# A change to a kernel

A Trainium2 kernel in Tile. Each change is traced through the code before it is run; then its result is given, and at the end why.

## The inputs

From the reference program:

~~~python
D_MODEL = 1024
BATCH = 1
SEQ = 1024
DEPTH = 2
DEC_BATCH = 8
DEC_SEQ = 16
PAST_LEN = 256
CHUNK = 64
Q_BLOCK = 128
D_POOL = D_MODEL // 2
POOL_WINDOWS = (2, 4, 8, 16)
N_POOL_GROUPS = 4
POOL_GROUP = D_POOL // N_POOL_GROUPS
POOL_HIST = max(POOL_WINDOWS) - 1
N_HEADS = 8
HEAD_DIM = 64
QK_DIM = 2 * HEAD_DIM
V_DIM = 2 * HEAD_DIM
Q_WIDTH = N_HEADS * QK_DIM
D_ATT = N_HEADS * V_DIM
ROPE_THETA = 10000.0
LN_EPS = 1e-5
RMS_EPS = 1e-5
ALPHA = (2 * DEPTH) ** 0.25
BETA = (8 * DEPTH) ** -0.25
IN_WIDTHS = (D_POOL, D_POOL, Q_WIDTH, Q_WIDTH, D_ATT, D_ATT, D_MODEL, D_MODEL)
IN_SPLITS = tuple(int(s) for s in np.cumsum(IN_WIDTHS)[:-1])
D_IN = sum(IN_WIDTHS)
kernel_name = "pool_diffattn_deepnorm_stream_step"
_drawn_inputs = setup_inputs
def setup_inputs(seed: int = 0) -> dict:
    key = jax.random.key(seed)
    ks = jax.random.split(key, 20)
    f32 = jnp.float32
    nrm = lambda k, shp: jax.random.normal(k, shp, f32)
    return {
        'x_prompt': nrm(ks[0], (BATCH, SEQ, D_MODEL)),
        'x_sample': nrm(ks[1], (DEC_BATCH, DEC_SEQ, D_MODEL)),
        'cache_k': nrm(ks[2], (DEPTH, DEC_BATCH, PAST_LEN, N_HEADS, QK_DIM)),
        'cache_v': nrm(ks[3], (DEPTH, DEC_BATCH, PAST_LEN, N_HEADS, V_DIM)),
        'state_pool': nrm(ks[4], (DEPTH, DEC_BATCH, POOL_HIST, D_POOL)),
        'ln_in_g': 1.0 + 0.02 * nrm(ks[5], (D_MODEL,)),
        'ln_in_b': 0.02 * nrm(ks[6], (D_MODEL,)),
        'w_in': nrm(ks[7], (DEPTH, D_MODEL, D_IN)) * D_MODEL ** -0.5,
        'w_pool': nrm(ks[8], (DEPTH, N_POOL_GROUPS, POOL_GROUP, POOL_GROUP)) * POOL_GROUP ** -0.5,
        'pool_scale': 1.0 + 0.02 * nrm(ks[9], (DEPTH, D_POOL)),
        'lambda_qk': 0.1 * nrm(ks[10], (DEPTH, 4, HEAD_DIM)),
        'subln_w': 1.0 + 0.02 * nrm(ks[11], (DEPTH, V_DIM)),
        'w_a': nrm(ks[12], (DEPTH, D_POOL, D_MODEL)) * (D_POOL ** -0.5) * BETA,
        'w_b': nrm(ks[13], (DEPTH, D_ATT, D_MODEL)) * (D_ATT ** -0.5) * BETA,
        'w_o': nrm(ks[14], (DEPTH, D_MODEL, D_MODEL)) * (D_MODEL ** -0.5) * BETA,
        'ln_g': 1.0 + 0.02 * nrm(ks[15], (DEPTH, D_MODEL)),
        'ln_b': 0.02 * nrm(ks[16], (DEPTH, D_MODEL)),
    }
def setup_inputs(seed=0):
    import zlib
    import numpy as np
    out = dict(_drawn_inputs(seed))
    spreads = {}
    factors = {'state_pool': 4.568,
     'ln_in_g': 2.679,
     'pool_scale': 23.392,
     'lambda_qk': 8.0,
     'subln_w': 54.395,
     'ln_in_b': 3.227}
    for name, (base, spread) in spreads.items():
        noise = np.random.default_rng([zlib.crc32(name.encode()), seed]).standard_normal(out[name].shape)
        drawn = base * np.exp(spread * noise) if base else spread * noise
        out[name] = __import__('jax').numpy.asarray(drawn.astype(out[name].dtype))
    for name, factor in factors.items():
        out[name] = (out[name] * factor).astype(out[name].dtype)
    return out
~~~

## The kernel

This version passes the check below. Parts that the changes do not touch are left out, as marked.

~~~python
import math
from contextlib import ExitStack
import numpy as np
import concourse.bass as bass
import concourse.tile as tile
from concourse import mybir
from concourse.masks import make_identity
from concourse._compat import with_exitstack
F32 = mybir.dt.float32
F32R = mybir.dt.float32r
AF = mybir.ActivationFunctionType
ALU = mybir.AluOpType
AX = mybir.AxisListType
P = 128
D = 1024
SEQ = 1024
DEPTH = 2
DB = 8
DS = 16
PAST = 256
T = SEQ + DB * DS
NT = T // P
NG = 3
GW = T // NG
H = 8
KD = D // P
HIST = 15
WINDOWS = (2, 4, 8, 16)
LN_EPS = 1e-5
RMS_EPS = 1e-5
ALPHA = (2 * DEPTH) ** 0.25
NEG = -1.0e30
# ... lines 33 to 38 stand in the diff
    nc = tc.nc
    V, S, G, PE = nc.vector, nc.scalar, nc.gpsimd, nc.tensor
    dma = nc.sync.dma_start
    const = ctx.enter_context(tc.tile_pool(name="const", bufs=1))
    small = ctx.enter_context(tc.tile_pool(name="small", bufs=3))
    xp = ctx.enter_context(tc.tile_pool(name="xp", bufs=1))
    wp = ctx.enter_context(tc.tile_pool(name="wp", bufs=1))
    dram = ctx.enter_context(tc.tile_pool(name="dram", bufs=1, space=bass.MemoryType.DRAM))
    psum = ctx.enter_context(tc.tile_pool(name="psum", bufs=1, space=bass.MemoryType.PSUM))
    def dr(name, shape):
        return dram.tile(shape, F32, tag=name, name=name)
    def bank(tag):
        return psum.tile([P, 512], F32, tag=tag, name="ps_" + tag, bufs=2 if tag == "tr" else 1)
    turn = [0]
    def ps_any():
        turn[0] += 1
        return bank(("lin", "tr", "o", "tr")[turn[0] % 4])
    def ps_two():
        return psum.tile([P, 2, 512], F32, tag="two", name="ps_two", bufs=2)
    pending = []
    def later(n, fn):
        pending.append([n, fn])
    def tick():
        due = []
        for e in pending:
            e[0] -= 1
            if e[0] <= 0:
                due.append(e)
        for e in due:
            pending.remove(e)
            e[1]()
    def flush():
        while pending:
            pending.pop(0)[1]()
    ident = const.tile([P, P], F32, name="ident")
# ... lines 74 to 81 left out
    G.memset(azt, 0.0)
    plan = []
    for l in range(DEPTH):
        for i in range(16):
            plan.append((a["wt"][l, U_Q + 2 * (i // 4) + (i % 2) + (U_K - U_Q if i % 4 >= 2 else 0)], KD, P))
        for u in range(2):
            for i in range(4):
                plan.append((a["wv"][l, u, i], 2, 512))
        for g in range(4):
            plan.append((a["wt"][l, U_PX + g], KD, P))
            plan.append((a["wt"][l, U_PG + g], KD, P))
        for d in range(KD):
            plan.append((a["wt"][l, U_GA + d], KD, P))
# ... lines 95 to 100 stand in the diff
        for u in range(2):
            for i in range(4):
                plan.append((a["wo"][l, u, i], 2, 512))
    class Weights:
        def __init__(self):
            self.staged = {}
            self.ready = {}
            self.nload = 0
            self.nsplit = 0
# ... lines 110 to 115 stand in the diff
                st = wp.tile([P, 1024], F32, tag="ws", name="ws", bufs=NS)
                dma(st[:, :k * n], src)
# ... lines 118 to 131 stand in the diff
                self.ready[i] = (hi[:, :c].rearrange("p (k n) -> p k n", k=k),
                                 lo[:, :c].rearrange("p (k n) -> p k n", k=k))
                self.nsplit += 1
                later(1, lambda: self.load(len(plan)))
        def get(self):
            i = self.nget
            self.nget += 1
# ... lines 139 to 144 stand in the diff
        wh, wl = w
        for k in range(nk):
            yield lambda k=k: (
                PE.matmul(ps, wh[:, k, :], xh[:, k, :], start=(k == 0), stop=False),
                PE.matmul(ps, wh[:, k, :], xl[:, k, :], start=False, stop=False),
                PE.matmul(ps, wl[:, k, :], xh[:, k, :], start=False, stop=(k == nk - 1)))
    def tmm(*args, **kw):
        for f in tmm_steps(*args, **kw):
            f()
    def nmm(ps, pieces, lh, ll, kp=2):
        n = len(pieces)
        for i, (wh, wl) in enumerate(pieces):
            for j in range(kp):
                k = kp * i + j
                PE.matmul(ps, lh(k), wh[:, j, :], start=(k == 0), stop=False)
                PE.matmul(ps, lh(k), wl[:, j, :], start=False, stop=False)
                PE.matmul(ps, ll(k), wh[:, j, :], start=False, stop=(k == n * kp - 1))
    def x_slot(g, which):
        return xp.tile([P, KD, GW], F32R, tag=f"x{g}{which}", name=f"x{g}{which}")
    def to_T(xn, t, xT):
        g, o = divmod(t, 3)
        if xT[0][g] is None:
            xT[0][g] = x_slot(g, "h")
            xT[1][g] = x_slot(g, "l")
        ps = ps_two()
        for b in range(2):
            for j in range(4):
                k = 4 * b + j
                PE.transpose(ps[:, b, j * P:(j + 1) * P], xn[:, k * P:(k + 1) * P], ident)
            hi = xT[0][g][:, 4 * b:4 * b + 4, o * P:(o + 1) * P]
            lo = xT[1][g][:, 4 * b:4 * b + 4, o * P:(o + 1) * P]
            src = ps[:, b, :].rearrange("p (j t) -> p j t", j=4)
            S.copy(hi, src)
            V.tensor_tensor(out=lo, in0=src, in1=hi.bitcast(F32), op=ALU.subtract)
    def ln_scale(stats):
        mv = small.tile([P, 2], F32, tag="mv", name="mv")
        V.bn_aggr(out=mv, in_=stats)
        ve = small.tile([P, 1], F32, tag="ve", name="ve")
        V.tensor_scalar(out=ve, in0=mv[:, 1:2], scalar1=LN_EPS, scalar2=None, op0=ALU.add)
# ... lines 184 to 200 stand in the diff
        return t
    x_d = [dr("x_d0", [T, D]), dr("x_d1", [T, D])]
    ctx.enter_context(tc.manual_schedule())
    def open_a1a(l):
        c = ctx.enter_context(ExitStack())
        return c, c.enter_context(tc.tile_pool(name=f"a1a_{l}", bufs=1, reuse_waits="tile"))
# ... lines 207 to 227 stand in the diff
    dma(cmask, a["cmask"])
# ... lines 229 to 259 stand in the diff
        ap_ctx, ap = opened or open_a1a(l)
        opened = None
        cos = ap.tile([P, T], F32, name="cos")
        sin = ap.tile([P, T], F32, name="sin")
        def rope_chunk(hp, kind, w1, w2, g):
            sc = (0.125, 1.0)[kind]
            c0 = g * GW
            ps = ps_two()
            p1, p2 = ps[:, 0, :GW], ps[:, 1, :GW]
            tmm(p1, w1, xh[g], xl[g])
            tmm(p2, w2, xh[g], xl[g])
            cg, sg = cos[:, c0:c0 + GW], sin[:, c0:c0 + GW]
            tt = [ap.tile([P, GW], F32, tag=f"rt{j}", name=f"rt{j}", bufs=2) for j in range(4)]
            def evac():
                for j, (pp, cc) in enumerate(((p1, cg), (p1, sg), (p2, cg), (p2, sg))):
                    V.scalar_tensor_tensor(out=tt[j], in0=pp, scalar=sc, in1=cc, op0=ALU.mult, op1=ALU.mult)
                G.tensor_tensor(out=tt[0], in0=tt[0], in1=tt[3], op=ALU.subtract)
                G.tensor_tensor(out=tt[2], in0=tt[2], in1=tt[1], op=ALU.add)
                dst = q_d if kind == 0 else kT
# ... lines 279 to 281 left out
                later(1, store)
            return evac
        def rope_pair():
            return W.get()[1], W.get()[1]
        if l == 0:
            W.fill()
        pq, pk = rope_pair(), rope_pair()
        first = True
        for g, what in ((0, "qk"), (1, "qk"), (2, "qk")):
            if l == 0:
                entry_upto(3 * g + 2)
            if first:
                dma(cos, a["cos"])
                dma(sin, a["sin"])
                first = False
            for kind, pr in ((0, pq), (1, pk)):
                ev = rope_chunk(0, kind, *pr, g)
                if g == 2:
# ... lines 300 to 308 stand in the diff
                for g in range(NG):
                    ev = rope_chunk(hp, kind, *pr, g)
                    if g == 2:
                        W.free(2)
                    ev()
                    tick()
        for u in range(2):
            pieces = [W.get()[1] for _ in range(4)]
            for t in range(NT):
                g, o = divmod(t, 3)
                ps = ps_any()
                nmm(ps, pieces, lambda k: xh[g][:, k, o * P:(o + 1) * P],
                    lambda k: xl[g][:, k, o * P:(o + 1) * P])
                if t == NT - 1:
                    W.free(4)
                vs = ap.tile([P, 512], F32, tag="vs", name="vs", bufs=2)
                S.copy(vs, ps)
                later(1, lambda t=t, u=u, vs=vs: dma(v_o[t * P:(t + 1) * P, u * 512:(u + 1) * 512], vs))
# ... lines 327 to 330 left out
        ap = ap_ctx.enter_context(tc.tile_pool(name=f"a1b_{l}", bufs=1, reuse_waits="tile"))
        lq = ap.tile([P, 4, 64], F32, tag="lq", name="lq")
        dma(lq.rearrange("p a b -> p (a b)"), a["lam"][l].to_broadcast([P, 256]))
        subc = small.tile([P, 1], F32, tag="subc", name="subc", bufs=2)
# ... lines 335 to 369 left out
        for pg in range(4):
# ... lines 371 to 392 left out
            while sh < win:
                nxt = ap.tile([P, XW], F32, tag=f"s{sh % 3}", name="sw")
                lo = 2 * sh - 1
# ... lines 396 to 400 left out
            w2 = W.get()[1]
            for g in range(NG):
                ps = ps_any()
                tmm(ps[:, :GW], w2, xh[g], xl[g])
                if g == 2:
                    W.free()
                sl = sg[:, g * GW:(g + 1) * GW]
                S.activation(out=sl, in_=ps[:, :GW], func=AF.Tanh, scale=0.5)
                V.scalar_tensor_tensor(out=sl, in0=sl, scalar=1.0, in1=ps[:, :GW], op0=ALU.add, op1=ALU.mult)
                tick()
            dma(a["o_hp"][l, pg * P:(pg + 1) * P, :], u[:, UW - HIST:UW])
            dma(a["o_hs"][l, pg * P:(pg + 1) * P], us[:, :, DS:])
            V.tensor_tensor(out=cur[:, HIST:HIST + win - 1], in0=cur[:, HIST:HIST + win - 1],
                            in1=cfix[:, pg, :win - 1], op=ALU.mult)
            V.scalar_tensor_tensor(out=pl[:, :SEQ], in0=cur[:, HIST:UW], scalar=1.0 / win, in1=u[:, HIST:UW],
                                   op0=ALU.mult, op1=ALU.subtract)
            V.scalar_tensor_tensor(out=pl[:, SEQ:].rearrange("p (b s) -> p b s", b=DB),
                                   in0=cur[:, UW:].rearrange("p (b s) -> p b s", b=DB)[:, :, HIST:],
                                   scalar=1.0 / win, in1=us[:, :, HIST:], op0=ALU.mult, op1=ALU.subtract)
            todo_pool = (pg, pl, wpl, sg)
        for d in range(KD):
            w1 = W.get()[1]
            ths = []
            for g in range(NG):
                ps = ps_any()
                tmm(ps[:, :GW], w1, xh[g], xl[g])
                if g == 2:
                    W.free()
                th = ap.tile([P, GW], F32, tag="th", name="th", bufs=4)
                S.activation(out=th, in_=ps[:, :GW], func=AF.Tanh, scale=0.5)
                ths.append(th)
                tick()
                if d == 0 and g == 1:
                    pool_mm(*todo_pool)
            w2 = W.get()[1]
            for g in range(NG):
                c = slice(g * GW, (g + 1) * GW)
                ps = ps_any()
                tmm(ps[:, :GW], w2, yah[:, :, c], yal[:, :, c], nk=4)
                if g == 2:
                    W.free()
                V.scalar_tensor_tensor(out=ths[g], in0=ths[g], scalar=1.0, in1=ps[:, :GW], op0=ALU.add, op1=ALU.mult)
                later(2, lambda d=d, c=c, m=ths[g]: dma(mt_d[d, :, 1, c], m))
                tick()
        flush()
        ap_ctx.close()
        ap_ctx = ctx.enter_context(ExitStack())
# ... lines 448 to 453 stand in the diff
                steps = list(tmm_steps(ps[:, :GW], w, xh[g], xl[g]))
                for i, f in enumerate(steps):
                    f()
                    if i in (2, 5):
                        yield
                if free:
                    W.free()
                th = ap.tile([P, GW], F32, tag="th", name="th", bufs=3)
                S.activation(out=th, in_=ps[:, :GW], func=AF.Tanh, scale=0.5)
# ... lines 463 to 472 stand in the diff
                for g in range(NG):
                    yield from unit_chunk(kind, d, w, g, g == NG - 1)
            ws = [(kind, d, W.get()[1]) for kind, d in order[-tail:]]
            for g in range(NG):
                for kind, d, w in ws:
                    yield from unit_chunk(kind, d, w, g, g == NG - 1)
                groups_done.append(g)
        groups_done = []
        heads = [dict() for _ in range(H + 1)]
        ITEMS = [0, 1, 2, 3, "d", 4, 5, 6, 7]
        def prep_load(h, m):
# ... lines 484 to 506 stand in the diff
            dma(vt, v_o[:SEQ, h * P:(h + 1) * P].rearrange("(b p) v -> p b v", p=P))
            heads[h]["vt"] = vt
        def load_dec(h):
            hd = heads[h]
            qn = ap.tile([P, P], F32, tag="qn", name="qn")
            kn = ap.tile([P, P], F32, tag="kn", name="kn")
            for hf in range(2):
                dma(qn[hf * 64:(hf + 1) * 64, :], q_d[hf, h * 64:(h + 1) * 64, SEQ:])
                dma(kn[hf * 64:(hf + 1) * 64, :], kT[hf, h * 64:(h + 1) * 64, SEQ:])
            vn = ap.tile([P, P], F32, tag="vn", name="vn")
            dma(vn, v_o[SEQ:, h * P:(h + 1) * P])
            hd["kc"] = []
            for g in range(2):
                kc = st4()
                dma(kc, a["ck"][l, h, :, 4 * g:4 * g + 4, :])
                hd["kc"].append(kc)
            hd["qkv"] = (qn, kn, vn)
# ... lines 524 to 530 left out
        def load_vc(h):
            heads[h]["vc"] = []
            for g in range(2):
                vc = st4()
                dma(vc, a["cv"][l, h, :, 4 * g:4 * g + 4, :])
                heads[h]["vc"].append(vc)
# ... lines 537 to 541 left out
        def s1_tile(h, i):
            hd = heads[h]
# ... lines 544 to 549 left out
            for m in range(2):
                qs, kh, kl = hd[m]
                s = ps_two()
                for b in range(nb):
                    PE.matmul(s[:, b, :cw], qs[:, i * P:(i + 1) * P], kh[:, b * c:b * c + cw], start=True, stop=False)
                    PE.matmul(s[:, b, :cw], qs[:, i * P:(i + 1) * P], kl[:, b * c:b * c + cw], start=False, stop=True)
                sps.append(s)
            for m in range(2):
                s = sps[m]
                V.memset(s[0:64, nb - 1, c - 64:c], NEG)
# ... lines 560 to 566 stand in the diff
                pt.append(p)
                lsum.append(ls_)
            hd["P", i] = (pt, lsum)
        def mix_tile(h, i):
            hd = heads[h]
            pt, lsum = hd["P", i]
            n = P * (i + 1)
            r2 = small.tile([P, 1], F32, tag="ar2", name="ar2")
            V.reciprocal(out=r2, in_=lsum[1])
            cc = small.tile([P, 1], F32, tag="acc", name="acc")
            V.scalar_tensor_tensor(out=cc, in0=lsum[0], scalar=nlam, in1=r2, op0=ALU.mult, op1=ALU.mult)
            V.scalar_tensor_tensor(out=pt[0][:, :n], in0=pt[1][:, :n], scalar=cc, in1=pt[0][:, :n],
                                   op0=ALU.mult, op1=ALU.add)
            V.reciprocal(out=hd["r1"][:, i:i + 1], in_=lsum[0])
        def s2a_tile(h, i):
            hd = heads[h]
            p = hd["P", i][0][0]
            ats = []
            for b0 in range(0, i + 1, 4):
                nn = min(4, i + 1 - b0)
                tr = bank("tr")
                for j in range(nn):
                    PE.transpose(tr[:, j * P:(j + 1) * P], p[:, (b0 + j) * P:(b0 + j + 1) * P], ident)
                at = ap.tile([P, 512], F32, tag="at", name="at", bufs=2)
# ... lines 591 to 594 left out
            V.tensor_copy(hd["osb"][:, i, :], o_ps)
            jk = ap.tile([P, P], F32, tag="jk", name="jk")
            S.activation(out=jk, in_=o_ps, func=AF.Square, accum_out=hd["ss"][:, i:i + 1])
        def s2b_tile(h, i):
            hd = heads[h]
            if i == 0:
                hd["osb"] = ap.tile([P, 9, P], F32, tag="osb", name="osb")
            o_ps = bank("o")[:, :P]
            for b in range(i + 1):
                PE.matmul(o_ps, hd["at"][b // 4][:, (b % 4) * P:(b % 4 + 1) * P], hd["vt"][:, b, :],
                          start=(b == 0), stop=(b == i))
            finish(hd, o_ps, i)
            del hd["P", i]
        def s1_dec(h):
            hd = heads[h]
            qn, kn, vn = hd["qkv"]
            qz = hd["qz"]
            sd = ps_two()
            for g in range(2):
                kc = hd["kc"][g]
                for j in range(4):
                    PE.matmul(sd[32 * j:32 * j + 32, g, :PAST],
                              qz[:, 4 * g + j].rearrange("p m s -> p (m s)"),
                              kc[:, j * PAST:(j + 1) * PAST], start=True, stop=True, tile_position=(0, 32 * j))
                PE.matmul(sd[:, g, PAST:PAST + P],
                          qz[:, 4 * g:4 * g + 4].rearrange("p b m s -> p (b m s)"), kn, start=True, stop=True)
            V.tensor_tensor(out=sd[:, :, PAST:PAST + P], in0=sd[:, :, PAST:PAST + P], in1=cmask, op=ALU.add)
# ... lines 622 to 628 stand in the diff
                             accum_out=dls[:, g:g + 1])
            hd["pd"] = (pdv, dls)
        def mix_dec(h):
            pdv, dls = heads[h]["pd"]
            rr = small.tile([P, 2], F32, tag="drc", name="drc")
            V.reciprocal(out=rr, in_=dls)
            V.tensor_scalar(out=rr, in0=rr, scalar1=sgn, scalar2=None, op0=ALU.mult)
            for g in range(2):
                V.tensor_scalar(out=pdv[:, g, :], in0=pdv[:, g, :], scalar1=rr[:, g:g + 1], scalar2=None,
                                op0=ALU.mult)
        def s2a_dec(h):
            pdv, _ = heads[h]["pd"]
            atl = ap.tile([P, DB * DS], F32, tag="atl", name="atl")
            heads[h]["atl"] = atl
            for g in range(2):
                tr = bank("tr")
                for j in range(3):
                    PE.transpose(tr[:, j * P:(j + 1) * P], pdv[:, g, j * P:(j + 1) * P], ident)
                tv = tr[:, :2 * P].rearrange("p (k u e m s) -> p k u e s m", k=2, u=2, e=2, m=2)
# ... lines 648 to 654 left out
        def s2b_dec(h):
# ... lines 656 to 658 left out
            for uu in range(4):
                PE.matmul(o_ps[32 * uu:32 * uu + 32, :], atl[:, 32 * uu:32 * uu + 32], vn, start=True, stop=False,
                          tile_position=(0, 32 * uu))
            for k in range(2):
                for e in range(2):
                    for uu in range(4):
                        g, u = divmod(uu, 2)
                        vcv = hd["vc"][g].rearrange("p (j k v) -> p j k v", j=4, k=2)
                        PE.matmul(o_ps[32 * uu:32 * uu + 32, :],
                                  azt[:, k, uu, e * 32:e * 32 + 32], vcv[:, 2 * u + e, k, :],
                                  start=False, stop=(k == 1 and e == 1), tile_position=(0, 32 * uu))
            finish(hd, o_ps, 8)
        def post_a(h):
            hd = heads[h]
            r1, ss, osb = hd["r1"], hd["ss"], hd["osb"]
            f = small.tile([P, 9], F32, tag="wv_", name="wv_", bufs=2)
            V.tensor_tensor(out=f, in0=r1, in1=r1, op=ALU.mult)
            V.tensor_tensor(out=f, in0=f, in1=ss, op=ALU.mult)
            V.tensor_scalar(out=f, in0=f, scalar1=1.0 / P, scalar2=RMS_EPS, op0=ALU.mult, op1=ALU.add)
# ... lines 678 to 706 stand in the diff
                if x is not None:
                    h, i = x
                    s2a_dec(h) if i == "d" else s2a_tile(h, i)
            def s2b(x):
                if x is None:
# ... lines 712 to 784 stand in the diff
        b_ctx = bc_ctx.enter_context(ExitStack())
# ... lines 786 to 810 stand in the diff
        c_ctx = bc_ctx.enter_context(ExitStack())
        ap = c_ctx.enter_context(tc.tile_pool(name=f"c_{l}", bufs=1, reuse_waits="tile"))
        last = l == DEPTH - 1
# ... lines 814 to 828 stand in the diff
            if n < len(cs):
                u, t = cs[n]
                out = []
                for kk in range(2):
                    h_ = ap.tile([P, 4, P], F32R, tag="mh", name="mh", bufs=3)
                    l_ = ap.tile([P, 4, P], F32R, tag="ml", name="ml", bufs=2)
                    src = mg[:, 4 * kk:4 * kk + 4, t * P:(t + 1) * P]
                    S.mul(h_, src, 0.5)
                    V.scalar_tensor_tensor(out=l_, in0=src, scalar=0.5, in1=h_.bitcast(F32),
                                           op0=ALU.mult, op1=ALU.subtract)
# ... lines 839 to 850 stand in the diff
                pieces = [W.get()[1] for _ in range(4)]
            ps = ps_any()
            mm = ms.pop(n)
            nmm(ps, pieces, lambda k: mm[k // 4][0][:, k % 4, :], lambda k: mm[k // 4][1][:, k % 4, :])
# ... lines 855 to 878 stand in the diff
    def cols(c0, n):
        return w_in[..., c0:c0 + n]
    def tiles(w):
        n = w.shape[-1] // P
        return w.reshape(DEPTH, KD, P, n, P).transpose(0, 3, 2, 1, 4)
    def rope_tiles(w):
        w = w.reshape(DEPTH, KD, P, 4, 2, 2, 2, 32)
        return w.transpose(0, 3, 6, 2, 1, 4, 5, 7).reshape(DEPTH, 8, P, KD, P)
# ... lines 887 to 893 left out
    r["x_prompt"] = f(inp["x_prompt"]).reshape(SEQ, D)
    r["x_sample"] = f(inp["x_sample"]).reshape(DB * DS, D)
# ... lines 896 to 904 left out
    st = np.asarray(inp["state_pool"]).reshape(DEPTH, DB, HIST, 4, P)
# ... lines 906 to 972 left out
~~~

## The check

Each version is built for the chip and then run in the instruction-level simulator with its race detector on. The run must end, and the outputs must be finite and agree with the reference within bounds. A version can fail by a data race, a semaphore race, a deadlock, NaN or inf, wrong values, a read of memory that it has not written, or a refusal by the build. The simulator fills memory that was never written with NaN and refuses most reads of bytes that still belong to an earlier tile. Tile gives a tile its slot at its first write; tiles of one tag take their slots in the order in which the code first writes them, while other ready work may be reordered; a deadlock over slots is found when the kernel is built.

## Change 1, to the kernel above

~~~diff
--- before.py
+++ after.py
@@ -33,6 +33,7 @@
 U_PX, U_PG, U_Q, U_K, U_GA, U_GB, U_AG = 0, 4, 8, 16, 24, 32, 40
 NU = 48
 NB = 6
+NW = 4
 NS = 2
 @with_exitstack
 def trunk(ctx, tc, a):
@@ -95,6 +96,7 @@
             plan.append((a["wa"][l, d], 4, P))
         for d in range(KD):
             plan.append((a["wt"][l, U_AG + d], KD, P))
+        for d in range(KD):
             plan.append((a["wt"][l, U_GB + d], KD, P))
         for d in range(KD):
             plan.append((a["wb"][l, d], KD, P))
@@ -110,6 +112,8 @@
             self.nfree = 0
             self.nget = 0
             self.lo_engine = V
+            self.live = []
+            self.limit = NB
         def load(self, upto):
             while self.nload < min(upto, len(plan), self.nsplit + NS):
                 src, k, n = plan[self.nload]
@@ -118,14 +122,20 @@
                 self.staged[self.nload] = st
                 self.nload += 1
         def fill(self):
-            while self.nsplit < min(len(plan), self.nfree + NB):
+            while self.nsplit < min(len(plan), self.nfree + self.limit):
                 i = self.nsplit
                 self.load(i + 1)
                 _, k, n = plan[i]
                 c = k * n
                 st = self.staged.pop(i)
-                hi = wp.tile([P, 1024], F32R, tag="wh", name="wh", bufs=NB)
-                lo = wp.tile([P, 1024], F32R, tag="wl", name="wl", bufs=NB)
+                if self.live.count(0) < NW:
+                    self.live.append(0)
+                    hi = wp.tile([P, 1024], F32R, tag="wh", name="wh", bufs=NW)
+                    lo = wp.tile([P, 1024], F32R, tag="wl", name="wl", bufs=NW)
+                else:
+                    self.live.append(1)
+                    hi = wp.tile([P, 1024], F32R, tag="fx", name="fx", bufs=2 * (NB - NW))
+                    lo = wp.tile([P, 1024], F32R, tag="fx", name="fx", bufs=2 * (NB - NW))
                 S.copy(hi[:, :c], st[:, :c])
                 self.lo_engine.tensor_tensor(out=lo[:, :c], in0=st[:, :c], in1=hi[:, :c].bitcast(F32),
                                              op=ALU.subtract)
@@ -139,6 +149,7 @@
             return i, self.ready.pop(i)
         def free(self, n=1):
             self.nfree += n
+            del self.live[:n]
             self.fill()
     W = Weights()
     def tmm_steps(ps, w, xh, xl, nk=KD):
@@ -184,17 +195,18 @@
         rs = small.tile([P, 1], F32, tag="rs", name="rs")
         G.tensor_tensor(out=rs, in0=ve, in1=mhalf[:, 0:1], op=ALU.pow)
         return mv, rs
-    def ln_norm(halves, mv, rs, gt, bt, pool, mul_eng):
+    def ln_norm(halves, mv, rs, pool, bufs):
         nm = small.tile([P, 1], F32, tag="nm", name="nm")
         V.scalar_tensor_tensor(out=nm, in0=mv[:, 0:1], scalar=-1.0, in1=rs, op0=ALU.mult, op1=ALU.mult)
-        xn = pool.tile([P, D], F32, tag="xn", name="xn", bufs=2)
+        xn = pool.tile([P, D], F32, tag="xn", name="xn", bufs=bufs)
         for b in range(2):
             S.activation(out=xn[:, b * 512:(b + 1) * 512], in_=halves[b], func=AF.Identity, bias=nm, scale=rs)
+        return xn
+    def ln_affine(xn, gt, bt, eng):
         for b in range(2):
             c = slice(b * 512, (b + 1) * 512)
-            mul_eng.tensor_tensor(out=xn[:, c], in0=xn[:, c], in1=gt[:, c], op=ALU.mult)
+            eng[b].tensor_tensor(out=xn[:, c], in0=xn[:, c], in1=gt[:, c], op=ALU.mult)
             G.tensor_tensor(out=xn[:, c], in0=xn[:, c], in1=bt[:, c], op=ALU.add)
-        return xn
     def bcast(pool, src, tag):
         t = pool.tile([P, D], F32, tag=tag, name=tag)
         dma(t, src.to_broadcast([P, D]))
@@ -207,21 +219,14 @@
     opened = open_a1a(0)
     xT = ([None] * NG, [None] * NG)
     entry = ctx.enter_context(ExitStack())
-    ep = entry.enter_context(tc.tile_pool(name="entry", bufs=1, reuse_waits="tile"))
-    e_x = {}
+    ep = entry.enter_context(tc.tile_pool(name="entry", bufs=1, side="right", reuse_waits="tile"))
+    e_x, e_mv, e_xn = {}, {}, {}
     def e_load(t):
-        x = ep.tile([P, D], F32, tag="x", name="x", bufs=3)
-        dma(x, a["x_prompt"][t * P:(t + 1) * P, :] if t < SEQ // P else a["x_sample"])
-        e_x[t] = x
-    def e_stats(t):
-        x = e_x[t]
-        st = small.tile([P, 2, 6], F32, tag="st", name="st")
-        for b in range(2):
-            V.bn_stats(out=st[:, b, :], in_=x[:, b * 512:(b + 1) * 512])
-        return ln_scale(st)
-    e_load(0)
-    e_load(1)
-    e_load(2)
+        if t < NT:
+            e_x[t] = ep.tile([P, D], F32, tag="x", name="x", bufs=3)
+            dma(e_x[t], a["x_prompt"][t * P:(t + 1) * P, :] if t < SEQ // P else a["x_sample"])
+    for t in range(3):
+        e_load(t)
     gt = bcast(ep, a["ln_in_g"], "gt")
     bt = bcast(ep, a["ln_in_b"], "bt")
     W.load(NS)
@@ -229,31 +234,42 @@
     dma(bdm, a["bdm"])
     dma(sab, a["sab"])
     dma(cfix, a["cfix"])
-    e_mv, e_xn = {}, {}
+    def e_stats(t):
+        x = e_x[t]
+        st = small.tile([P, 2, 6], F32, tag="st", name="st")
+        for b in range(2):
+            V.bn_stats(out=st[:, b, :], in_=x[:, b * 512:(b + 1) * 512])
+        e_mv[t] = ln_scale(st)
+    def e_norm(t):
+        x = e_x[t]
+        e_xn[t] = ln_norm([x[:, :512], x[:, 512:]], *e_mv.pop(t), ep, 3)
+        e_load(t + 3)
+    def e_affine(t):
+        ln_affine(e_xn[t], gt, bt, (V, V))
     def entry_steps():
-        for t in range(NT + 2):
-            if t < NT:
-                e_mv[t] = e_stats(t)
-            if 1 <= t <= NT:
-                u = t - 1
-                x = e_x[u]
-                e_xn[u] = ln_norm([x[:, :512], x[:, 512:]], *e_mv.pop(u), gt, bt, ep, V)
-                dma(x_d[0][u * P:(u + 1) * P, :], e_xn[u])
-                if u + 3 < NT:
-                    e_load(u + 3)
-            if t >= 2:
-                to_T(e_xn.pop(t - 2), t - 2, xT)
-            yield t - 2
+        for n in range(NT + 3):
+            if n < NT:
+                e_stats(n)
+            if 0 <= n - 1 < NT:
+                e_norm(n - 1)
+            if 0 <= n - 2 < NT:
+                e_affine(n - 2)
+            if n >= 3:
+                dma(x_d[0][(n - 3) * P:(n - 2) * P, :], e_xn[n - 3])
+                to_T(e_xn[n - 3], n - 3, xT)
+                yield n - 3
     estep = entry_steps()
     def entry_upto(t):
         for r in estep:
             if r >= t:
                 break
+    tail = None
     for l in range(DEPTH):
         lam_init = 0.8 - 0.6 * math.exp(-0.3 * l)
         q_d = dr(f"q_d{l}", [2, 512, T])
         mt_d = dr(f"mt_d{l}", [KD, P, 2, T])
-        yg_d = dr(f"yg_d{l}", [H, P, 2, T])
+        g_d = dr(f"g_d{l}", [H, P, T])
+        y_d = dr(f"y_d{l}", [H, P, T])
         kT = a["o_k"][l]
         v_o = a["o_v"][l]
         xh, xl = xT
@@ -300,9 +316,11 @@
                     W.free(2)
                 ev()
                 tick()
+        flush()
         if l == 0:
-            flush()
             entry.close()
+        else:
+            tail.close()
         for hp in range(1, H // 2):
             for kind in range(2):
                 pr = rope_pair()
@@ -448,6 +466,8 @@
         ap = ap_ctx.enter_context(tc.tile_pool(name=f"a2_{l}", bufs=1, reuse_waits="tile"))
         def st4():
             return ap.tile([P, 1024], F32, tag="st4", name="st4", bufs=2)
+        def fx():
+            return wp.tile([P, 1024], F32, tag="fx", name="fx", bufs=2 * (NB - NW))
         def filler():
             def unit_chunk(kind, d, w, g, free):
                 ps = bank("lin")
@@ -463,10 +483,10 @@
                 c = slice(g * GW, (g + 1) * GW)
                 if kind == 0:
                     V.scalar_tensor_tensor(out=th, in0=th, scalar=1.0, in1=ps[:, :GW], op0=ALU.add, op1=ALU.mult)
-                dst = yg_d[d, :, 1, c] if kind == 0 else mt_d[d, :, 0, c]
+                dst = g_d[d, :, c] if kind == 0 else mt_d[d, :, 0, c]
                 later(2, lambda: dma(dst, th))
                 yield
-            order = [(k, d) for d in range(H) for k in range(2)]
+            order = [(k, d) for k in range(2) for d in range(H)]
             tail = 3
             for kind, d in order[:-tail]:
                 w = W.get()[1]
@@ -484,23 +504,23 @@
             r0 = h * 64 + m * 32
             out = []
             for kind in range(2):
-                stg = st4()
+                stg = fx()
                 src = q_d if kind == 0 else kT
                 for dup in range(2):
                     for hf in range(2):
                         o = dup * 64 + hf * 32
                         dma(stg[o:o + 32, :], src[hf, r0:r0 + 32, :SEQ])
                 out.append(stg)
-            heads[h]["stg"] = out
+            heads[h]["stg", m] = out
         def prep_split(h, m):
-            sq, sk = heads[h].pop("stg")
+            sq, sk = heads[h].pop(("stg", m))
             qs = ap.tile([P, SEQ], F32R, tag=f"qs{m}", name="qs")
             S.copy(qs, sq)
             V.tensor_tensor(out=qs[64:, :], in0=sq[64:, :], in1=qs[64:, :].bitcast(F32), op=ALU.subtract)
             kh = ap.tile([P, SEQ], F32R, tag=f"kh{m}", name="kh")
             S.copy(kh, sk)
             kl = ap.tile([P, SEQ], F32R, tag=f"kl{m}", name="kl")
-            V.tensor_tensor(out=kl, in0=sk, in1=kh.bitcast(F32), op=ALU.subtract)
+            G.tensor_tensor(out=kl, in0=sk, in1=kh.bitcast(F32), op=ALU.subtract)
             heads[h][m] = (qs, kh, kl)
         def load_v(h):
             vt = ap.tile([P, 8, P], F32, tag="vt", name="vt", bufs=2)
@@ -560,7 +580,7 @@
                 sv = s[:, 0:nb, 0:c]
                 nm = small.tile([P, 1], F32, tag="anm", name="anm", bufs=4)
                 V.tensor_reduce(out=nm, in_=sv, axis=AX.XY, op=ALU.max, negate=True)
-                p = ap.tile([P, 1024], F32, tag="p", name="p", bufs=4)
+                p = ap.tile([P, 1024], F32, tag="p", name="p", bufs=3)
                 ls_ = small.tile([P, 1], F32, tag="als", name="als", bufs=4)
                 S.activation(out=p[:, :n].rearrange("p (b c) -> p b c", b=nb), in_=sv, func=AF.Exp,
                              bias=nm, accum_out=ls_)
@@ -622,7 +642,7 @@
             dnm = small.tile([P, 2], F32, tag="dnm", name="dnm")
             V.tensor_reduce(out=dnm, in_=sd[:, :, :PAST + P], axis=AX.X, op=ALU.max, negate=True)
             dls = small.tile([P, 2], F32, tag="dls", name="dls")
-            pd = ap.tile([P, 1024], F32, tag="p", name="p", bufs=4)
+            pd = ap.tile([P, 1024], F32, tag="p", name="p", bufs=3)
             pdv = pd[:, :768].rearrange("p (g c) -> p g c", g=2)
             for g in range(2):
                 S.activation(out=pdv[:, g, :], in_=sd[:, g, :PAST + P], func=AF.Exp, bias=dnm[:, g:g + 1],
@@ -678,29 +698,46 @@
             G.tensor_tensor(out=f, in0=f, in1=mhalf[:, :9], op=ALU.pow)
             G.tensor_tensor(out=f, in0=f, in1=r1, op=ALU.mult)
             G.tensor_tensor(out=osb, in0=osb, in1=f.unsqueeze(2).to_broadcast([P, 9, P]), op=ALU.mult)
-        def post_b(h):
+        def post_b(h, direct=False):
             osb = heads[h]["osb"]
-            for b0 in range(0, 9, 3):
+            gsb = heads[h]["gsb"]
+            for g in range(NG):
+                c = slice(g * GW, (g + 1) * GW)
                 tr = bank("tr")
                 for j in range(3):
-                    PE.transpose(tr[:, j * P:(j + 1) * P], osb[:, b0 + j, :], ident)
+                    PE.transpose(tr[:, j * P:(j + 1) * P], osb[:, 3 * g + j, :], ident)
                 ysb = ap.tile([P, GW], F32, tag="th", name="ysb", bufs=3)
-                S.activation(out=ysb, in_=tr[:, :GW], func=AF.Copy, scale=subc)
-                later(1, lambda b0=b0, ysb=ysb: dma(yg_d[h, :, 0, b0 * P:(b0 + 3) * P], ysb))
+                V.scalar_tensor_tensor(out=ysb, in0=tr[:, :GW], scalar=subc, in1=gsb[:, c], op0=ALU.mult,
+                                       op1=ALU.mult)
+                if direct:
+                    y_hilo(h, g, ysb)
+                else:
+                    dma(y_d[h, :, c], ysb)
         yh, yl = [None] * NG, [None] * NG
-        def y_load(h, g):
-            t = st4()
-            c = slice(g * GW, (g + 1) * GW)
-            tv = t[:, :2 * GW].rearrange("p (a t) -> p a t", a=2)
-            dma(tv, yg_d[h, :, :, c])
-            return tv
-        def y_split(h, g, tv):
+        yst = {}
+        def g_load(h):
+            t = ap.tile([P, T], F32, tag="gsb", name="gsb")
+            dma(t, g_d[h])
+            heads[h]["gsb"] = t
+        def y_load(h, n, g):
+            t = fx()
+            tv = t[:, :n * GW].rearrange("p (a t) -> p a t", a=n)
+            dma(tv, y_d[h:h + n, :, g * GW:(g + 1) * GW].rearrange("h p t -> p h t"))
+            yst[h, g] = (tv, n)
+        def y_hilo(h, g, src, n=1):
             if yh[g] is None:
                 yh[g] = x_slot(g, "h")
                 yl[g] = x_slot(g, "l")
-            G.tensor_tensor(out=tv[:, 0], in0=tv[:, 0], in1=tv[:, 1], op=ALU.mult)
-            S.copy(yh[g][:, h, :], tv[:, 0])
-            V.tensor_tensor(out=yl[g][:, h, :], in0=tv[:, 0], in1=yh[g][:, h, :].bitcast(F32), op=ALU.subtract)
+            hi, lo = yh[g][:, h:h + n, :], yl[g][:, h:h + n, :]
+            if n == 1:
+                hi, lo = yh[g][:, h, :], yl[g][:, h, :]
+            S.copy(hi, src)
+            V.tensor_tensor(out=lo, in0=src, in1=hi.bitcast(F32), op=ALU.subtract)
+        def y_split(h, g):
+            tv, n = yst.pop((h, g))
+            y_hilo(h, g, tv, n) if n > 1 else y_hilo(h, g, tv[:, 0])
+        SUBS = {0: 1, 1: 1, 2: 1, 3: 2, "d": 2, 4: 2, 5: 2, 6: 3, 7: 4}
+        posted = []
         def attention():
             prev = None
             def s2a(x):
@@ -712,73 +749,104 @@
                     return
                 h, i = x
                 s2b_dec(h) if i == "d" else s2b_tile(h, i)
-                if i == "d" and h + 1 < H:
-                    prep_load(h + 1, 0)
-            prep_load(0, 0)
+            def prep(h):
+                for m in range(2):
+                    prep_load(h, m)
+            prep(0)
             load_v(0)
+            yield
             yield
             prep_split(0, 0)
             yield
-            prep_load(0, 1)
+            prep_split(0, 1)
             yield
             yield
-            prep_split(0, 1)
-            yield
+            load_dec(0)
             for h in range(H):
                 start_head(h)
                 for n, i in enumerate(ITEMS):
+                    s2a(prev)
                     if i == "d":
                         mk_qz(h)
                         s1_dec(h)
-                        load_vc(h)
                     else:
                         s1_tile(h, i)
-                    if n == 0:
-                        load_dec(h)
-                    if n == 6 and h + 1 < H:
-                        load_v(h + 1)
-                    if n == 8 and h + 1 < H:
+                    if i == 7 and h + 1 < H:
                         prep_split(h + 1, 0)
                     yield
                     if n == 1 and h > 0:
                         post_b(h - 1)
-                    if n == 8 and h + 1 < H:
-                        prep_load(h + 1, 1)
-                    s2a(prev)
-                    yield
+                        posted.append(h - 1)
                     s2b(prev)
                     mix_dec(h) if i == "d" else mix_tile(h, i)
                     prev = (h, i)
-                yield
-                s2a(prev)
-                yield
-                s2b(prev)
-                prev = None
-                post_a(h)
-                if h + 1 < H:
-                    prep_split(h + 1, 1)
-                yield
+                    if n == 0 and h > 0:
+                        post_a(h - 1)
+                        g_load(h - 1)
+                    if i == 1 and h + 1 < H:
+                        prep_load(h + 1, 0)
+                        prep_load(h + 1, 1)
+                    if i == 2:
+                        load_vc(h)
+                    if i == 4 and h + 1 < H:
+                        load_v(h + 1)
+                        load_dec(h + 1)
+                    if i == 7 and h + 1 < H:
+                        prep_split(h + 1, 1)
+                    for _ in range(SUBS[i] - 1):
+                        yield
+            s2a(prev)
             yield
-            post_b(H - 1)
+            s2b(prev)
+            post_a(H - 1)
+            g_load(H - 1)
+        ytodo = [(hn, g) for g in range(NG) for hn in ((0, 2), (2, 2), (4, 2), (6, 1))]
+        ylive = []
+        def y_step():
+            if ylive and ylive[0][2] <= 0:
+                h, g, _ = ylive.pop(0)
+                y_split(h, g)
+            for e in ylive:
+                e[2] -= 1
+            if ytodo and len(ylive) < 3:
+                (h, n), g = ytodo[0]
+                if g in groups_done and h + n - 1 in posted and len(posted) >= H - 1:
+                    ytodo.pop(0)
+                    y_load(h, n, g)
+                    ylive.append([h, g, 2])
         fil = filler()
         att = attention()
         W.lo_engine = G
+        W.limit = NW
         for _ in att:
-            if next(fil, 0) == 0:
-                pass
+            next(fil, None)
             tick()
+            y_step()
         for _ in fil:
             tick()
+            y_step()
+        W.lo_engine = V
+        W.limit = NB
+        while ytodo or ylive:
+            tick()
+            y_step()
+        w0 = W.get()[1]
+        bps = [ps_two(), ps_two()]
+        part = []
+        for g in range(NG):
+            ps = bps[g // 2][:, g % 2, :GW]
+            st = list(tmm_steps(ps, w0, yh[g], yl[g]))
+            for f in st[:KD - 1]:
+                f()
+            part.append((ps, st[KD - 1]))
+            if g == 1:
+                post_b(H - 1, direct=True)
         flush()
-        W.lo_engine = V
-        ys = [(h, g) for g in range(NG) for h in range(H)]
-        tvs = {}
-        for n in range(len(ys) + 2):
-            if n < len(ys):
-                tvs[n] = y_load(*ys[n])
-            if n >= 2:
-                y_split(*ys[n - 2], tvs.pop(n - 2))
         ap_ctx.close()
+        tail = ctx.enter_context(ExitStack())
+        cp = tail.enter_context(tc.tile_pool(name=f"cp_{l}", bufs=1, side="right", reuse_waits="tile"))
+        zb = cp.tile([P, 3, 512], F32, name="zb")
+        stats = cp.tile([P, NT, 2, 6], F32, name="stats")
         bc_ctx = ctx.enter_context(ExitStack())
         bp = bc_ctx.enter_context(tc.tile_pool(name=f"bc_{l}", bufs=1, reuse_waits="tile"))
         mg = bp.tile([P, KD, T], F32, name="mg")
@@ -786,25 +854,29 @@
         ap = b_ctx.enter_context(tc.tile_pool(name=f"b_{l}", bufs=1, reuse_waits="tile"))
         chunks = [(d, g) for d in range(KD) for g in range(NG)]
         gates = {}
-        def g_load(n):
+        def g_load_(n):
             if n < len(chunks):
                 d, g = chunks[n]
-                t = ap.tile([P, 2, GW], F32, tag="mt", name="mt", bufs=4)
+                t = ap.tile([P, 2, GW], F32, tag="mt", name="mt", bufs=3)
                 dma(t, mt_d[d, :, :, g * GW:(g + 1) * GW])
                 gates[n] = t
         for n in range(3):
-            g_load(n)
+            g_load_(n)
         for n, (d, g) in enumerate(chunks):
-            if g == 0:
-                w = W.get()[1]
-            ps = ps_any()
-            tmm(ps[:, :GW], w, yh[g], yl[g])
+            if d == 0:
+                ps, f = part[g]
+                f()
+            else:
+                if g == 0:
+                    w = W.get()[1]
+                ps = ps_any()[:, :GW]
+                tmm(ps, w, yh[g], yl[g])
             if g == 2:
                 W.free()
             t = gates.pop(n)
-            V.scalar_tensor_tensor(out=t[:, 0], in0=t[:, 0], scalar=1.0, in1=ps[:, :GW], op0=ALU.add, op1=ALU.mult)
+            V.scalar_tensor_tensor(out=t[:, 0], in0=t[:, 0], scalar=1.0, in1=ps, op0=ALU.add, op1=ALU.mult)
             G.tensor_tensor(out=mg[:, d, g * GW:(g + 1) * GW], in0=t[:, 0], in1=t[:, 1], op=ALU.add)
-            g_load(n + 3)
+            later(1, lambda n=n: g_load_(n + 3))
             tick()
         flush()
         b_ctx.close()
@@ -814,15 +886,13 @@
         xT = ([None] * NG, [None] * NG)
         dst = a["o_y"] if last else x_d[1]
         za = xp.tile([P, 6, 512], F32, tag="x2h", name="za")
-        zb = ap.tile([P, 3, 512], F32, name="zb")
-        stats = ap.tile([P, NT, 2, 6], F32, name="stats")
         cs = [(u, t) for u in range(2) for t in range(NT)]
         zs, ms, mvs, xns = {}, {}, {}, {}
         def z_load(n):
             if n < len(cs):
                 u, t = cs[n]
                 z = (za[:, t, :] if t < 6 else zb[:, t - 6, :]) if u == 0 else \
-                    ap.tile([P, 512], F32, tag="z1", name="z1", bufs=2)
+                    cp.tile([P, 512], F32, tag="z1", name="z1", bufs=2)
                 dma(z, x_d[l][t * P:(t + 1) * P, u * 512:(u + 1) * 512])
                 zs[u, t] = z
         def m_split(n):
@@ -839,12 +909,16 @@
                     out.append((h_, l_))
                 ms[n] = out
         def norm_step(t):
-            xns[t] = ln_norm([zs.pop((0, t)), zs.pop((1, t))], *mvs.pop(t), gt, bt, ap, G)
+            xns[t] = ln_norm([zs.pop((0, t)), zs.pop((1, t))], *mvs.pop(t), cp, 2)
+        def affine_step(t):
+            ln_affine(xns[t], gt, bt, (V, G))
             later(1, lambda: dma(dst[t * P:(t + 1) * P, :], xns[t]))
+        def t_step(t):
+            if not last:
+                to_T(xns[t], t, xT)
         z_load(0)
-        z_load(1)
-        gt = bcast(ap, a["ln_g"][l], "gt")
-        bt = bcast(ap, a["ln_b"][l], "bt")
+        gt = bcast(cp, a["ln_g"][l], "gt")
+        bt = bcast(cp, a["ln_b"][l], "bt")
         m_split(0)
         for n, (u, t) in enumerate(cs):
             if t == 0:
@@ -855,24 +929,31 @@
             if t == NT - 1:
                 W.free(4)
             m_split(n + 1)
+            if u == 1 and t >= 1:
+                norm_step(t - 1)
             z = zs[u, t]
             V.scalar_tensor_tensor(out=z, in0=z, scalar=ALPHA, in1=ps, op0=ALU.mult, op1=ALU.add)
             V.bn_stats(out=stats[:, t, u, :], in_=z)
-            z_load(n + 2)
+            z_load(n + 1)
             if u == 1:
                 mvs[t] = ln_scale(stats[:, t])
                 if t >= 1:
-                    norm_step(t - 1)
-                if t >= 2 and not last:
-                    to_T(xns[t - 2], t - 2, xT)
+                    affine_step(t - 1)
+                if t >= 2:
+                    t_step(t - 2)
             tick()
         norm_step(NT - 1)
-        if not last:
-            to_T(xns[NT - 2], NT - 2, xT)
-            to_T(xns[NT - 1], NT - 1, xT)
-        flush()
-        c_ctx.close()
-        bc_ctx.close()
+        affine_step(NT - 1)
+        t_step(NT - 2)
+        if last:
+            flush()
+            c_ctx.close()
+            bc_ctx.close()
+            tail.close()
+        else:
+            c_ctx.close()
+            bc_ctx.close()
+            later(1, lambda t_step=t_step: t_step(NT - 1))
 def _layout(inp):
     f = np.ascontiguousarray
     w_in = np.asarray(inp["w_in"]).reshape(DEPTH, KD, P, 7168)
~~~

### Trace

1. The diff in order.
   - `NW = 4` is added. The plan orders all AG units before all GB units.
   - `Weights` gains `live` and `limit`. Weights go to `wh`/`wl` (4 slots each) or in pairs to a new tag `fx` with `2 * (NB - NW)` = 4 slots.
   - `ln_norm` is split into `ln_norm` and `ln_affine`, and entry becomes four stages on the right side.
   - `yg_d` becomes `g_d` and `y_d`.
   - `tail.close()` comes after the layer-1 rope start.
   - `prep_load` stages in `fx()`, the `kl` subtraction moves to G, and `p` has 3 slots.
   - `post_b` multiplies by the gate `gsb`; `y_load`/`y_hilo` use `fx`.
   - The attention order, the `y_step` pump and `bps`/`part` matmuls are new. `zb`, `stats`, `z1`, `xn`, `gt` and `bt` move to `cp`.

2. Plan order. The filler uses `order = [(k, d) for k in range(2) for d in range(H)]`, so AG0..AG7 come first and then GB0..GB7. The plan appends U_AG for eight d and then U_GB for eight d. These agree, including the last three GB units taken together as `order[-tail:]`. The nested `tail = 3` is local to `filler`, so it does not overwrite the outer `tail`.

3. Kinds in `live`. Does every `wh` allocation have a slot? The first fill gives plan entries 0..5 the kinds 0,0,0,0,1,1. Each rope `W.free(2)` removes two of one kind and adds two of the same kind.
   - After 16 rope entries, live is 16..21 = 1,1,0,0,0,0.
   - The first V half frees 16..19 (1,1,0,0) and adds 22..25 = 0,0,1,1.
   - The second frees 20..23 and adds 26..29 = 0,0,0,0, leaving 24,25 = 1,1.
   - From there on each freed entry is replaced by one of its own kind, so kinds repeat with period six: 30,31, then 36,37, then 42,43, then 48,49 are kind 1.

   At most four entries are of kind 0, so `wh` itself fits.

4. State on entering the layer-0 attention. The plan has consumed 16 rope, 8 V, 8 pool and 16 GA/wa entries, 48 in all, while `limit` was still NB = 6. Thus `nsplit` is 54 and live is 48..53 = 1,1,0,0,0,0. Entries 48 and 49 are AG0 and AG1, and their hi and lo tiles hold all four `fx` slots. `W.limit = NW` only stops further fills; it does not release these tiles. Some pool frees lie in left-out lines, but any six live entries hold at most four of kind 0, so at least two are in `fx`.

5. First trip of the loop. `for _ in att` enters `attention` before `next(fil, None)`. The call `prep(0)` runs `prep_load` for m = 0 and 1, and each allocates two `fx()` tiles. Their first writes are DMAs of `q_d` and `kT`. With four slots held, the first two need AG0's pair to be released and the other two need AG1's. Could these DMAs merely wait on the sync queue while compute proceeds? That alone is possible, so the compute streams must be followed.

6. Streams by hand.
   - att part 1: four prep loads and `load_v(0)` on sync. Filler step 1: AG0, group 0, matmul steps 0..2 into the `lin` bank.
   - att part 2: nothing. Filler step 2: matmul steps 3..5.
   - att part 3: `prep_split(0, 0)`, beginning `S.copy(qs, sq)` on ScalarE. Filler step 3: the last matmuls, then `S.activation(out=th, in_=ps[:, :GW], ...)`, also on ScalarE, followed by the VectorE read of the same `ps`.

   The Trainium skill's PSUM page says the ScalarE and VectorE queues are strict FIFO. In the written order under `tc.manual_schedule()`, the copy stands in front of the first Tanh of the filler.

7. Can AG0 be released before that copy? Its release needs the matmuls of groups 1 and 2, since `W.free()` and the last reads come at g == 2. `bank("lin")` has `bufs=2 if tag == "tr" else 1`, hence one slot. Group 1 cannot write it until group 0's Tanh and multiply have read it. The Tanh is behind `S.copy(qs, sq)`. The copy waits for `sq`'s DMA, the DMA waits for an `fx` slot, and that slot waits for AG0's later matmuls. The cycle is copy → DMA → slot → group 1 matmul → Tanh → copy. VectorE has a matching hold, because the `qs` subtraction precedes the filler's multiply.

8. Is there another way out? The plan reads AG0 only in the filler, so nothing earlier frees it. Even if the Tanh could pass the copy, AG0 and AG1 need six `th` tiles out of three slots, and their `dma(dst, th)` stores stand on the sync queue behind prep loads waiting for AG1. In the written order that is a second cycle. Only a scheduler that moves both kinds of work past their blocked predecessors would escape, and the printed lines do not establish that for a manually scheduled section.

9. `st4` has two slots. `load_vc(h)` at i == 2 waits for `kc`, read by `s1_dec` after tile 3. Two filler steps at SUBS 2 and one at SUBS 1 make three steps, about one `th` store. Nothing in `s1_dec` needs `vc`, so this closes. For later heads, `prep_load(h + 1, ...)` comes after both splits of head h, so its `fx` tiles have readers already written.

10. Values. `gsb` for h-1 is loaded at n = 0 after `post_a`, and is read by `post_b(h - 1)` at n = 1. The transposed `osb` times `subc` times the gate is the former product. `y_step` requires `groups_done` before the x slots are reused, and `posted` before `y_d` is read. The `part` banks take step 7 of each group later with start only at k = 0; the three groups use separate banks. `V` reads one PSUM operand in `post_b`, and `G` in the `kl` split touches SBUF only.

11. Forecast. The first fault met is the slot cycle at the opening of layer-0 attention: four new `fx` stages are requested while two unread weight pairs fill the tag, and the copy using a stage precedes the evacuation needed to finish those weights. It depends on no timing as long as the written engine order holds. The remaining doubt is how far the builder reorders under `manual_schedule`. Nothing else examined ranks above it.

Verdict before the run: it deadlocks (chance of passing: 22 in 100).

### Result

The version deadlocked.

~~~text
DeadlockException: Deadlock detected!
Tile ps_lin_4590 (needed by I-4591, InstMatmult from kernel.py::159) is waiting for a slot of tag 'lin' of pool 'psum' (bufs=1); all of that tag's slots are held by ps_lin_4548.
Tile fx_4526 (needed by I-4527, InstDMACopy from kernel.py::512) is waiting for a slot of tag 'fx' (without tag= or offset=, a tile's tag is its name) of pool 'wp' (bufs=4); all of that tag's slots are held by fx_4187, fx_4188, fx_4237, fx_4238.
If the tiles on a line above must be live at the same time, raise bufs= for their tag or give some of them another tag.
  line 1039, in kernel: with tile.TileContext(nc) as tc:
~~~

## Trying a fix

Steps 4 and 7 found it: fx_4187, fx_4188, fx_4237 and fx_4238 are the AG0 and AG1 pairs, fx_4526 is a `prep_load` stage, and ps_lin_4590 closes the cycle. A repair must lower `W.limit` before plan entries 48 and 49 are filled.

~~~diff
--- before.py
+++ after.py
@@ -437,4 +437,5 @@
                                    scalar=1.0 / win, in1=us[:, :, HIST:], op0=ALU.mult, op1=ALU.subtract)
             todo_pool = (pg, pl, wpl, sg)
+        W.limit = NW
         for d in range(KD):
             w1 = W.get()[1]
@@ -818,5 +819,4 @@
         att = attention()
         W.lo_engine = G
-        W.limit = NW
         for _ in att:
             next(fil, None)
~~~

The 16 frees of the GA and `wa` loop retire every older entry. Two are not replaced, and each later fill sees at most three live entries, so it takes `wh`/`wl`. All four `fx` slots are then free for `prep(0)`, in both layers. No take needs more than three ready pairs before `W.limit = NB` returns. The remaining risk is a hidden second cycle over `st4`, `th` or `small`, or a rounding or space fault; the printed lines show none. Chance of passing: 77 in 100.

The patched version passed the check.

The run confirms that the build accepts the slots and that the outputs agree; the patched version was not run on a chip. The patch cures the fault and gives up prefetch depth, two pairs fewer from the start of the GA and `wa` loop. In layer 0 the line could also stand later, for example just before GA5, entry 42, is freed. "A repair must lower `W.limit`" is too strong: a separate tag for the stages would also break this cycle.

## Why change 1 failed

While all slots of a tag are held, one returns only when the last use of its holder, read or write, has run, so those last uses may not all stand behind work that waits for such a slot. The rule comes from the message and the code; the trace took the strict FIFO of the engine queues from the Trainium skill's PSUM page. Before the change the weights filled `wh` and `wl` with NB slots each, while `prep_load` staged in `st4`, so neither could take a slot that the other waited for.

On a chip. The build stops while the instructions are being ordered, so no program exists and nothing reaches a chip.

The trace in hindsight. Right outcome, right cause. Steps 4 to 7 decided it.

Step 9 is false where it says "make three steps". Between `load_vc(h)` at i == 2 and `s1_dec` there are two yields, both from i == 3. Its closure still stands.

Steps 3 and 4 rested partly on pool lines left out; the four holders named agree with them. Step 6 assumed that the written order holds under `tc.manual_schedule()`, which the result supports and which bears on the doubt of step 11. The second cycle of step 8, through the `th` stores, was not reported. The patched version has `fx` empty when attention starts, so it lacks this cycle too.

To carry over. When weight prefetch and staging loads share a tag, count which prefetched tiles still hold its slots at the first staging load. Then check whether their remaining readers stand, directly or through other waits, behind a consumer of the new load on an in-order engine. If they do, lower the prefetch limit early enough for those tiles to be consumed, or give the stages a tag of their own.
